# A change to a kernel

A Trainium2 kernel in Tile. Each change is traced through the code before it is run; then its result is given, and at the end why.

## The inputs

From the reference program:

~~~python
D_MODEL = 2048
BATCH = 1
SEQ = 256
DEPTH = 4
N_MIXERS = 3
RMS_EPS = 1e-6
RWKV_HEAD_DIM = 64
RWKV_HEADS = D_MODEL // RWKV_HEAD_DIM
DECAY_LORA = 96
AAA_LORA = 96
MV_LORA = 64
RWKV_LN_EPS = 64e-5
ATT_HEAD_DIM = 128
DILATED_CONFIG = ((128, 1), (512, 4), (2048, 16))
ATT_GROUPS = len(DILATED_CONFIG)
ATT_HEADS_PER_GROUP = D_MODEL // (2 * ATT_HEAD_DIM)
ATT_BRANCH = ATT_HEADS_PER_GROUP * ATT_HEAD_DIM
ATT_QKV = 3 * ATT_GROUPS * ATT_BRANCH
ATT_BLOCK = 128
ROPE_THETA = 500000.0
ROPE_DIM = ATT_HEAD_DIM // 4
POOL_WINDOWS = (2, 4, 8, 16)
POOL_WIDTH = D_MODEL
POOL_GROUP = POOL_WIDTH // len(POOL_WINDOWS)
DEPTH_2 = 2
EPS = 1e-6
GRID_W = 64
HEAD_DIM = 128
ATTN_HEADS = D_MODEL // 256
KV_HEADS = max(1, ATTN_HEADS // 4)
ATTN_WIDTH = ATTN_HEADS * HEAD_DIM
KV_WIDTH = KV_HEADS * HEAD_DIM
Q_BLOCK = 128
ROPE_THETA_2 = 10000.0
ROPE_HALF = HEAD_DIM // 2
LRU_WIDTH = D_MODEL // 2
LRU_BLOCKS = 8
LRU_BLOCK = LRU_WIDTH // LRU_BLOCKS
LRU_C = 8.0
CONV_W = 4
def setup_inputs(seed=0):
    out = dict(first_inputs(seed))
    for name, value in second_inputs(seed + 1).items():
        if name != "x":
            out[name + "_2"] = value
    return out
def setup_inputs(seed=0):
    import zlib
    import numpy as np
    out = dict(_drawn_inputs(seed))
    spreads = {}
    factors = {'a_w1': 8.0,
     'a_w2': 8.0,
     'a_lnx_b': 3.488,
     'a_v0': 21.453,
     'b_qn_w': 6.572,
     'b_kn_w': 6.23,
     'q_norm_gain_2': 8.0,
     'k_norm_gain_2': 8.0,
     'lru_ba_2': 5.103,
     'lru_bx_2': 2.967,
     'a_v1': 8.0,
     'a_v2': 7.338}
    for name, (base, spread) in spreads.items():
        noise = np.random.default_rng([zlib.crc32(name.encode()), seed]).standard_normal(out[name].shape)
        drawn = base * np.exp(spread * noise) if base else spread * noise
        out[name] = __import__('jax').numpy.asarray(drawn.astype(out[name].dtype))
    for name, factor in factors.items():
        out[name] = (out[name] * factor).astype(out[name].dtype)
    return out
~~~

## The kernel

This version passes the check below. Parts that the changes do not touch are left out, as marked.

~~~python
import math
from contextlib import ExitStack, contextmanager
import numpy as np
import concourse.bass as bass
import concourse.bacc as bacc
import concourse.tile as tile
from concourse import mybir
from concourse.bass_utils import run_bass_kernel_spmd
F32 = mybir.dt.float32
FR = mybir.dt.float32r
I32 = mybir.dt.int32
AF = mybir.ActivationFunctionType
OP = mybir.AluOpType
AX = mybir.AxisListType
PSUM = bass.MemoryType.PSUM
DRAM = bass.MemoryType.DRAM
T = 256
D = 2048
PRIO = 1000
ORDER = mybir.DependencyInfo(mybir.DependencyClass.NoSync, mybir.DependencyReason.DATA)
C0 = math.exp(-0.5)
PERIOD = 40.0
VEC_SPEC = [
# ... lines 24 to 27 left out
VOFF = {}
# ... lines 29 to 32 left out
NVEC = _o
# ... lines 34 to 60 left out
CONSTS, COFF = make_consts()
# ... lines 62 to 65 left out
        row = []
# ... lines 67 to 80 left out
TABLES = make_tables()
KEPT = {"wr": 3, "wh": 5, "wl": 5, "ah": 4, "al": 4, "q4": 8, "z": 4, "xr": 3, "ssq": 2, "jk": 1, "rs_v": 2, "rstd": 2, "hrstd": 2}
BANKS = {True: {"ps": 2, "tp": 2, "gm": 2, "gy": 2}, False: {"ps": 4, "tp": 2, "gm": 2}}
class State:
    def __init__(self):
        self.acts = [None] * 4
        self.h = [None] * 4
        self.xx = [None] * 4
        self.rstd = self.hr = None
        self.rb = None
class Builder:
    def __init__(self, tc, ctx, I, out):
        self.tc, self.nc, self.ctx, self.I, self.out = tc, tc.nc, ctx, I, out
# ... lines 94 to 96 left out
        self.sb1 = e(tc.tile_pool(name="sb1", bufs=1))
        for tag, n in KEPT.items():
            self.pools[tag] = e(tc.tile_pool(name="p_" + tag, bufs=n))
        self.dram = e(tc.tile_pool(name="dr", bufs=1, space=DRAM))
        self.cst = self.sb1.tile([128, CONSTS.shape[1]], F32, name="cst")
        self.vec = self.sb1.tile([128, NVEC], F32, name="vec")
        self.omka = self.sb1.tile([128, 32], F32, name="omka")
        self.ident = self.c("ident")
        self.mhalf = self.sb1.tile([128, 16], F32, name="mhalf")
        self.nc.gpsimd.memset(self.mhalf, -0.5)
# ... lines 107 to 114 left out
    def layer(self):
        with ExitStack() as st:
            self.lctx, self.lpools = st, {}
            yield
            self.lctx, self.lpools = None, None
    def spawn(self, gen, after=0.0):
        self.seq += 1
        self.tasks.append([self.now + after, self.seq, gen])
    def _run(self):
        t = min(self.tasks, key=lambda a: (a[0], a[1]))
        self.tasks.remove(t)
        self.now = max(self.now, t[0])
        try:
            dt = next(t[2])
        except StopIteration:
            return
        t[0] = max(t[0], self.now - 1.0) + dt
        self.tasks.append(t)
    def pump(self, us):
        self.now += us
        end = self.now
        while self.tasks and min(a[0] for a in self.tasks) <= end:
            self._run()
    def urgent(self, gen):
        while True:
            with self.tc.high_priority(offset=PRIO):
                dt = next(gen, None)
            if dt is None:
                return
            yield dt
    def drain(self, cond=None):
        while self.tasks and not (cond and cond()):
            self._run()
        assert cond is None or cond()
    def pe(self, us):
        self.now += us
    def c(self, n):
        o, w = COFF[n]
        return self.cst[:, o:o + w]
    def v(self, name, row, tiles, ft):
        o = VOFF[name] + row * tiles + ft
        return self.vec[:, o:o + 1]
    def t(self, tag, shape, dt=F32, bufs=2):
        if tag in KEPT:
            assert bufs in (2, KEPT[tag]), tag
            return self.pools[tag].tile(shape, dt, name=tag)
        if tag not in self.lpools:
            self.lpools[tag] = self.lctx.enter_context(
                self.tc.tile_pool(name="p_" + tag, bufs=bufs, reuse_waits="tile"))
        return self.lpools[tag].tile(shape, dt, name=tag)
    def p(self, tag, shape=(128, 512)):
        key = "psum_" + tag
        if key not in self.lpools:
            for a, n in self.banks.items():
                self.lpools["psum_" + a] = self.lctx.enter_context(
                    self.tc.tile_pool(name="q_" + a, bufs=n, space=PSUM, reuse_waits="tile"))
        return self.lpools[key].tile(list(shape), F32, name="q" + tag)
    def tp(self):
        return self.p("tp", (128, 2, 256))
    def gm(self, shape=(128, 512)):
        return self.p("gm", shape)
    def split(self, hi, lo, src, eng=None):
        cast = self.nc.scalar.copy(hi, src)
        (eng or self.nc.vector).tensor_tensor(lo, src, hi.bitcast(F32), OP.subtract)
        return cast
    def weights(self, src, shape):
# ... lines 181 to 185 left out
        for k in range(2):
# ... lines 187 to 189 left out
            if self.wcount < 6 and self.opening is not None:
                self.tc.add_manual_dep(cast.ins, self.opening.ins.name, ORDER, reason="the first layer's input comes first")
        return hi, lo
    def act_pair(self):
        return self.t("ah", [128, 4, 256], FR, 4), self.t("al", [128, 4, 256], FR, 4)
    def proj(self, w, col0, n, acts, consume, chunks=None, after=None, bank="ps"):
        nc = self.nc
        chunks = list(range(len(acts))) if chunks is None else list(chunks)
        pts = [self.p(bank) for _ in range(2)]
        for c in chunks:
            self.drain(lambda: acts[c] is not None)
            ah, al = acts[c]
            for j in range(2):
                r0 = c * 512 + j * 256
                wh, wl = self.weights(w[r0:r0 + 256, col0:col0 + n].rearrange("(k p) n -> p k n", p=128), [128, 2, n])
                for k in range(2):
# ... lines 206 to 208 left out
                    for t in range(2):
                        o = pts[t][:, :n]
                        sl = slice(t * 128, t * 128 + 128)
                        nn = n
                        for u, v, x in ((ah, wh, 0), (ah, wl, 1), (al, wh, 2)):
                            for c1 in range(0, n, nn):
                                cs = slice(c1, c1 + nn)
                                nc.tensor.matmul(o[:, cs], u[:, kk, sl], v[k][:, cs], start=st and x == 0 and c1 == 0, stop=sp and x == 2, skip_group_check=True)
                    if not sp:
                        self.pump(1.29)
            if after and c in after:
# ... lines 220 to 222 left out
    def to_fm(self, src, nft, consume):
        nc = self.nc
        for fp in range(nft // 2):
            q = self.tp()
            for f in range(2):
                for t in range(2):
                    nc.tensor.transpose(q[:, f, t * 128:t * 128 + 128],
                                        src[:, t, (fp * 2 + f) * 128:(fp * 2 + f) * 128 + 128], self.ident)
            self.pe(0.43)
            consume(fp, q)
            yield 0.9
    def acts_from(self, src, box, c, scale=None):
        nc = self.nc
        hi, lo = self.act_pair()
        def consume(fp, q):
            if scale is None:
                self.split(hi[:, fp * 2:fp * 2 + 2], lo[:, fp * 2:fp * 2 + 2], q)
                return
            for f in range(2):
                ft = fp * 2 + f
                nc.scalar.activation(hi[:, ft], q[:, f], AF.Copy, scale=scale(ft))
                nc.vector.scalar_tensor_tensor(lo[:, ft], q[:, f], scale(ft), hi[:, ft].bitcast(F32),
                                               OP.mult, OP.subtract)
        yield from self.to_fm(src, 4, consume)
        box[c] = (hi, lo)
    def rsqrt(self, v, n, pre="rq"):
        y = self.t(pre + "_y", [128, 2 if pre == "rq" else 16], F32, 2)[:, :n]
        self.nc.gpsimd.tensor_tensor(y, v, self.mhalf[:, 0:n], OP.pow)
        return y
    def row_ssq(self, g):
        nc = self.nc
        if g == 0:
            self.ssq = self.t("ssq", [128, 2, 4], F32, 2)
        junk = self.t("jk", [128, 512], F32, 1)
        for t in range(2):
            nc.scalar.activation(junk, self.x[g][:, t], AF.Square, accum_out=self.ssq[:, t, g:g + 1])
    def row_rstd(self, eps=1e-6):
        nc = self.nc
        v = self.t("rs_v", [128, 2], F32, 2)
        nc.vector.tensor_reduce(v, self.ssq, AX.X, OP.add)
        nc.vector.tensor_scalar(v, v, 1.0 / D, eps, op0=OP.mult, op1=OP.add)
        r = self.t("rstd", [128, 2], F32, 2)
        nc.gpsimd.tensor_tensor(r, v, self.mhalf[:, 0:2], OP.pow)
        hr = self.t("hrstd", [128, 2], F32, 2)
        nc.vector.tensor_scalar(hr, r, 0.5, None, op0=OP.mult)
        return r, hr
    def bcast(self, ap1d, tag, n, bufs=2):
        tl = self.t(tag, [128, n], F32, bufs)
        self.nc.sync.dma_start(tl, bass.AP(tensor=ap1d.tensor, offset=ap1d.offset, ap=[[0, 128], [1, n]]))
        return tl
    def load_x(self, xin, first):
        nc, I = self.nc, self.I
# ... lines 275 to 279 left out
        for g in range(4):
            self.x[g] = self.t("q4", [128, 2, 512], F32, 8)
            nc.sync.dma_start(self.x[g], self.xd[g].rearrange("(t p) n -> p t n", p=128))
            if g == 0:
                nc.sync.dma_start(self.cst, I["consts"])
                nc.sync.dma_start(self.vec, I["vecs"])
        o = VOFF["a_k_a"]
# ... lines 287 to 290 left out
    def prep(self, st, g):
        gen = self._prep(st, g, self.following)
        return self.urgent(gen) if g == 3 and self.following not in (0, 3) else gen
    def _prep(self, st, g, li):
        if li in (0, 3):
            yield from self.prep_rwkv(st, g, li)
        elif li in (1, 2, 4, 5):
            name, row = ("norm_w", li) if li < 4 else ("norm_gain_2", li - 4)
            yield from self.acts_from(self.x[g], st.acts, g, lambda ft: self.v(name, row, 16, g * 4 + ft))
            if g == 3:
                st.rstd, st.hr = self.row_rstd()
        else:
            yield from self.finish(st, g, li)
    def w_out(self, w, outs, chunks, last=True):
        nc = self.nc
        self.uid += 1
        store = not last or self.following in (0, 1, 2, 3, 4, 5)
        xd = [self.dram.tile([256, 512], F32, name="xd%d_%d" % (self.uid, g)) for g in range(4)] if store else None
        if last:
# ... lines 310 to 320 left out
            def add(pts, xt=xt, g=g):
                for t in range(2):
                    nc.vector.tensor_tensor(xt[t], pts[t], xt[t], OP.add)
                    if store:
                        nc.sync.dma_start(xd[g][t * 128:t * 128 + 128, :], xt[t])
                if last:
                    self.row_ssq(g)
# ... lines 328 to 340 left out
    def w_out_rwkv(self, w, outs):
        nc = self.nc
        self.uid += 1
        xd = [self.dram.tile([256, 512], F32, name="xd%d_%d" % (self.uid, g)) for g in range(4)]
# ... lines 345 to 348 left out
        def add(pts, g, last):
            for t in range(2):
                nc.vector.tensor_tensor(xs[g][:, t], pts[t], xs[g][:, t], OP.add)
                if last:
                    nc.sync.dma_start(xd[g][t * 128:t * 128 + 128, :], xs[g][:, t])
            if last:
                self.row_ssq(g)
# ... lines 356 to 358 left out
        for g in range(4):
# ... lines 360 to 363 left out
            if g == 3:
                for i in range(3):
                    self.spawn(self.prep(self.nxt, i))
            self.proj(w, g * 512, 512, outs, lambda pts, g=g: add(pts, g, True), None if g == 0 else (3,), None, ("ps", "gy")[g % 2])
        self.spawn(self.prep(self.nxt, 3), 1.0)
        self.xd = xd
    def finish(self, st, g, li):
        nc = self.nc
        o = self.x[g]
        dst = self.out.rearrange("(t p) n -> p t n", p=128)
        if li is None:
            nc.sync.dma_start(dst[:, :, g * 512:g * 512 + 512], o)
            return
        gn = self.bcast(self.I["final_gain_2"][g * 512:g * 512 + 512], "fin", 512, 2)
        nc.gpsimd.tensor_tensor(o, o, gn.unsqueeze(1).to_broadcast([128, 2, 512]), OP.mult)
        yield 1.0
        if g == 3:
            rstd, _ = self.row_rstd()
            for i in range(4):
                for t in range(2):
                    if i % 2 == t:
                        nc.scalar.activation(self.x[i][:, t], self.x[i][:, t], AF.Copy, scale=rstd[:, t:t + 1])
                    else:
                        nc.vector.tensor_scalar(self.x[i][:, t], self.x[i][:, t], rstd[:, t:t + 1], None, op0=OP.mult)
                nc.sync.dma_start(dst[:, :, i * 512:i * 512 + 512], self.x[i])
    def prep_rwkv(self, st, g, li):
        nc = self.nc
        hc = self.t("q4", [128, 4, 256], F32, 8)
        def consume(fp, q):
            for f in range(2):
                ft = fp * 2 + f
                w = self.v("norm_w", li, 16, g * 4 + ft)
                if f:
                    nc.vector.tensor_scalar(hc[:, ft], q[:, f], w, None, op0=OP.mult)
                else:
                    self.opening = nc.scalar.activation(hc[:, ft], q[:, f], AF.Copy, scale=w)
        yield from self.to_fm(self.x[g], 4, consume)
        st.h[g] = hc
        if g < 3:
            return
        while any(h is None for h in st.h):
            yield 0.5
        with self.tc.high_priority(offset=PRIO):
            st.rstd, _ = self.row_rstd()
            dg = self.t("kk", [128, 2, 128], F32, 1)
            for t in range(2):
                nc.vector.tensor_scalar(dg[:, t], self.ident, st.rstd[:, t:t + 1], None, op0=OP.mult)
            q = self.tp()
            for t in range(2):
                nc.tensor.matmul(q[:, 0, t * 128:t * 128 + 128], self.c("ones"), dg[:, t], start=True, stop=True)
            self.pe(0.44)
            rb = self.t("kkb", [128, 256], F32, 1)
            nc.scalar.copy(rb, q[:, 0])
        st.rb = rb
    def opened(self, st, u, after):
        nc = self.nc
        c, a = u // 2, u % 2
        if a == 0:
            st.xx[c] = self.t("q4", [128, 4, 256], F32, 8)
        s = slice(a * 2, a * 2 + 2)
        h, xx = st.h[c][:, s], st.xx[c][:, s]
        ins = nc.vector.tensor_tensor(h, h, st.rb.unsqueeze(1).to_broadcast([128, 2, 256]), OP.mult)
        if after is not None:
            self.tc.add_manual_dep(ins.ins, after.ins.name, ORDER, reason="mixes that the stream waits for come first")
        eng = nc.gpsimd if c else nc.vector
        eng.tensor_tensor(xx[:, :, 1:256], h[:, :, 0:255], h[:, :, 1:256], OP.subtract)
        eng.tensor_scalar(xx[:, :, 0:1], h[:, :, 0:1], -1.0, None, op0=OP.mult)
    def rwkv(self, ia, li):
        nc, I = self.nc, self.I
        st = self.nxt
        self.banks = BANKS[True]
        def mixed(m, j, c, a):
            for f in range(2):
                ft = a * 2 + f
                mu = self.v("a_mu", ia * 6 + j, 16, c * 4 + ft)
                ins = nc.vector.scalar_tensor_tensor(m[:, f], st.xx[c][:, ft], mu, st.h[c][:, ft], OP.mult, OP.add)
            return ins
        kept = [self.dram.tile([128, 4, 2, 4, 256], F32, name="mix%d_%d" % (ia, j)) for j in range(4)]
        def keep(j, c, pair):
            for i in range(2):
                nc.sync.dma_start(kept[j][:, c, i], pair[i].bitcast(F32))
        def mix(j, box, c):
            hi, lo = self.act_pair()
            for a in range(2):
                m = self.t("e2", [128, 2, 256], F32, 7)
                mixed(m, j, c, a)
                self.split(hi[:, a * 2:a * 2 + 2], lo[:, a * 2:a * 2 + 2], m)
            keep(j, c, (hi, lo))
            box[c] = (hi, lo)
            yield 0.0
        def first_mix(j, box):
            while st.rb is None:
                yield 0.3
            self.opened(st, 0, None)
            self.opened(st, 1, None)
            pair = None
            for u in range(8):
                c, a = u // 2, u % 2
                pair = pair if a else self.act_pair()
                m = self.t("e2", [128, 2, 256], F32, 7)
                last = mixed(m, j, c, a)
                if u < 6:
                    self.opened(st, u + 2, last)
                s = slice(a * 2, a * 2 + 2)
                self.split(pair[0][:, s], pair[1][:, s], m)
                if a:
# ... lines 470 to 472 left out
        def keep_g():
            for c in range(4):
                hl = self.t("GM", [128, 2, 4, 256], FR, 3)
                for a in range(2):
                    m = self.t("e2", [128, 2, 256], F32, 7)
                    mixed(m, 3, c, a)
                    s = slice(a * 2, a * 2 + 2)
                    self.split(hl[:, 0, s], hl[:, 1, s], m)
                    yield 3.0
                keep(3, c, (hl[:, 0], hl[:, 1]))
        def again(j, box, c):
            hi, lo = self.act_pair()
            for i, d in enumerate((hi, lo)):
                nc.sync.dma_start(d.bitcast(F32), kept[j][:, c, i])
            box[c] = (hi, lo)
            yield 0.0
        def lora_w(w1, n):
            w1 = w1.rearrange("(k p) n -> p k n", p=128)
            ws = []
            for a in range(2):
                raw = self.t("wr", [128, 8, n], F32, 3)
                nc.sync.dma_start(raw, w1[:, a * 8:a * 8 + 8])
                hi, lo = self.t("z", [128, 8, n], FR, 4), self.t("z", [128, 8, n], FR, 4)
                self.split(hi, lo, raw)
                ws.append((hi, lo))
            return ws
        def lora_mm(q, ws, c, ah, al):
            wh, wl = ws[c // 2]
            for f in range(4):
                k = (c % 2) * 4 + f
                nc.tensor.matmul(q, wh[:, k], ah[:, f], start=(c == 0 and f == 0), stop=False)
                nc.tensor.matmul(q, wh[:, k], al[:, f], start=False, stop=False)
                nc.tensor.matmul(q, wl[:, k], ah[:, f], start=False, stop=(c == 3 and f == 3))
            self.pe(1.3)
        def lora_fin(q, n, tag, func):
            hd = self.t(tag, [n + 1, 256], F32, 1)
            nc.scalar.activation(hd[0:n], q, func)
            nc.gpsimd.memset(hd[n:n + 1], 1.0)
            hid[tag] = hd
        hid = {}
        def lora(j, w1, n, tag, func):
# ... lines 514 to 519 left out
            for c in range(4):
# ... lines 521 to 525 left out
                for f in range(4):
                    nc.tensor.matmul(q, ws[c // 2][:, (c % 2) * 4 + f], ms[f // 2][:, f % 2], start=(c == 0 and f == 0),
                                     stop=(c == 3 and f == 3))
                self.pe(1.72)
            lora_fin(q, n, tag, func)
        def lora_v(box):
            ws = lora_w(I["a_v1"][ia - 1], 64)
            q = self.gm()[0:64, 0:256]
            for c in range(4):
                while box[c] is None:
                    yield 1.0
                lora_mm(q, ws, c, *box[c])
                yield 2.0
            lora_fin(q, 64, "hv", AF.Copy)
        def spill(dst):
            def consume(pts):
                for t in range(2):
                    s = self.t("st", [128, 512], F32, 2)
                    nc.scalar.copy(s, pts[t])
                    nc.sync.dma_start(dst[t * 128:t * 128 + 128, :], s)
            return consume
        scr = {}
        for nm in "krv":
            scr[nm] = [self.dram.tile([256, 512], F32, name="%s%d_%d" % (nm, ia, g)) for g in range(4)]
        if ia == 0:
            self.vfirst = scr["v"]
        S = self.S = {"scr": scr, "hid": hid, "done": [False] * 8, "gate": [False] * 4, "chunks": [False] * 8, "inv": [False] * 8, "rec": [False] * 8, "ops": [False] * 8, "z": [None] * 4, "g": [None] * 4}
# ... lines 553 to 580 left out
        for g in range(4):
            def gate(pts, g=g):
                if S["z"][g] is None:
                    S["z"][g] = self.t("z", [128, 2, 512], F32, 4)
                zt = S["z"][g]
                for hb in range(2):
                    cs = slice(hb * 256, hb * 256 + 256)
                    if not S["done"][g * 2 + hb]:
                        for t in range(2):
                            nc.scalar.activation(zt[:, t, cs], pts[t][:, cs], AF.Tanh, scale=0.5)
# ... lines 591 to 599 left out
        def acts(c):
            while not (S["done"][2 * c] and S["done"][2 * c + 1]):
                yield 1.0
            yield from self.acts_from(S["z"][c], outs, c)
# ... lines 604 to 607 left out
    def rwkv_blocks(self, ia):
        S = self.S
        for b in range(8):
            while not S["g"][b // 2] or "hv" not in S["hid"] or (b > 0 and not S["ops"][b - 1]):
                yield 1.0
            self.spawn(self.urgent(self.rwkv_block(ia, b)))
            yield PERIOD
    def rwkv_block(self, ia, b):
        nc, I, S = self.nc, self.I, self.S
# ... lines 617 to 620 left out
        def load(t, src):
            nc.sync.dma_start(t, src[g][:, o:o + 256].rearrange("(t p) n -> p t n", p=128))
            return t
        def tmp():
            return self.t("e2", B2, F32, 7)
        def lora2(w2, n):
            wt = self.t("lw", [n + 1, 256], F32, 2 - (ia > 0))
            nc.sync.dma_start(wt, w2[:, c0:c0 + 256])
            return wt
# ... lines 630 to 649 left out
        def lora_out(wt, hid):
            q = self.p("tp", (128, 2, 256))
            for f in range(2):
                nc.tensor.matmul(q[:, f], wt[:, f * 128:f * 128 + 128], hid, start=True, stop=True)
            self.pe(0.9)
            s = tmp()
            nc.scalar.activation(s, q, AF.Tanh, scale=0.5)
            nc.scalar.activation(s, s, AF.Copy, scale=0.5, bias=0.5)
            return s
# ... lines 659 to 661 left out
        if ia > 0:
            yield 1.5
            q = self.p("tp", (128, 2, 256))
            for t in range(2):
                nc.tensor.matmul(q[:, t], hv[:, t * 128:t * 128 + 128], v2, start=True, stop=True)
            self.pe(0.9)
            th = tmp()
            nc.scalar.activation(th, q, AF.Tanh, scale=0.5)
# ... lines 670 to 691 left out
        yield 6.0
        while b > 2 and not S["chunks"][b - 3]:
            yield 1.0
        AR = self.t("q4", [128, 2, 4, 128], F32, 8)
        BK = self.t("q4", [128, 2, 4, 128], F32, 8)
        def slot(tl, f, outer):
            v = tl[:, f].rearrange("p c n -> p (c n)").rearrange("p (q n) -> p q n", n=256)
            if outer != bool(f):
                return v.rearrange("p q (a n) -> p q a n", n=64)[:, :, 0:4:3, :]
            return v[:, :, 64:192].rearrange("p q (a n) -> p q a n", n=64)
        def v4(tl, f):
            return tl[:, f].rearrange("p (q a n) -> p q a n", a=2, n=64)
        def e4(tl, f, lo):
            return tl[:, f * 4:f * 4 + 4].rearrange("p (q a) n -> p q a n", a=2)[:, :, :, lo:lo + 64]
        def fm(src):
            q = self.p("tp", (128, 2, 256))
            for f in range(2):
                for t in range(2):
                    nc.tensor.transpose(q[:, f, t * 128:t * 128 + 128], src[:, t, f * 128:f * 128 + 128], self.ident)
            self.pe(0.43)
            return q
        qk = fm(kt)
        kf = tmp()
        for f in range(2):
            ka = b * 2 + f
            nc.scalar.activation(kf[:, f], av[:, f], AF.Identity, scale=self.v("a_k_a", ia, 16, ka),
                                 bias=self.omka[:, ia * 16 + ka:ia * 16 + ka + 1])
        k2 = tmp()
        nc.vector.tensor_tensor(k2, kf, qk, OP.mult)
        for f in range(2):
            nc.gpsimd.tensor_tensor(slot(BK, f, True), v4(k2, f), e4(en, f, 0), OP.mult)
        yield 1.5
        qr = fm(rt)
        pr = tmp()
        nc.vector.tensor_tensor(pr, qr, k2, OP.mult)
        for f in range(2):
            nc.vector.tensor_tensor(slot(AR, f, True), v4(qr, f), e4(ep, f, 1), OP.mult)
        yield 2.0
        qkk = fm(kk)
        for f in range(2):
            nc.vector.tensor_tensor(slot(AR, f, False), v4(qkk, f), e4(ep, f, 0), OP.mult)
        ka_ = tmp()
        nc.vector.scalar_tensor_tensor(ka_, qkk, -1.0, av, OP.mult, OP.mult)
        for f in range(2):
            nc.gpsimd.tensor_tensor(slot(BK, f, False), v4(ka_, f), e4(en, f, 0), OP.mult)
        S["ops"][b] = True
        rkc = self.t("rkc", [128, 2, 2], F32, 2)
        nc.gpsimd.tensor_tensor(rkc, self.c("half").unsqueeze(1).to_broadcast([128, 2, 2]),
                                self.vec[:, VOFF["a_r_k"] + ia * 16 + b * 2:VOFF["a_r_k"] + ia * 16 + b * 2 + 2]
                                .unsqueeze(2).to_broadcast([128, 2, 2]), OP.mult)
        yield 3.0
        qb = self.p("tp", (128, 512))
        for t in range(2):
            for f in range(2):
                nc.tensor.matmul(qb[:, t * 4 + f * 2:t * 4 + f * 2 + 2], pr[:, f, t * 128:t * 128 + 128], rkc[:, f],
                                 start=True, stop=True)
        self.pe(0.9)
        bon = self.t("bon", [128, 8], F32, 2)
        nc.scalar.copy(bon, qb[:, 0:8])
        GM = self.t("GM", [128, 4, 4, 128], F32, 3)
        gmask = self.c("gmask")
        for f in range(2):
            qs = [self.p("tp", (128, 4, 128)) for _ in range(2)]
            for c in range(4):
                for hp in range(2):
                    rs = slice(hp * 64, hp * 64 + 64)
                    nc.tensor.matmul(qs[hp][:, c], BK[rs, f, c], AR[rs, f, c], start=True, stop=True)
            self.pe(0.9)
            for hp in range(2):
                nc.vector.tensor_tensor(GM[:, f * 2 + hp].rearrange("p (q a) n -> p q (a n)", a=2),
                                        qs[hp].rearrange("p (q a) n -> p q (a n)", a=2),
                                        gmask[:, f * 128:f * 128 + 256].unsqueeze(1).to_broadcast([128, 2, 256]), OP.mult)
            yield 1.0
        half = (slice(0, 64), slice(64, 128))
        while b > 0 and not S["rec"][b - 1]:
            yield 1.0
        GM2 = GM.rearrange("p h (q a) n -> p (h q) a n", a=2)
        Md = self.t("Md", [128, 32, 8], F32, 1)
        for i in range(4):
            rs = slice(i * 32, i * 32 + 32)
            for f in range(2):
                us = slice(f * 4, f * 4 + 4)
                nc.scalar.copy(Md[rs, :, us].rearrange("p c u -> p u c"), GM2[rs, us, (1 - i // 2) ^ f, rs])
        Mc = self.t("Mc", [128, 16, 8], F32, 1)
        odd = self.c("odd16")
        nc.scalar.activation(Mc, Md[:, 0:16], AF.Copy, scale=odd[:, 0:1])
        nc.vector.scalar_tensor_tensor(Mc, Md[:, 16:32], odd[:, 1:2], Mc, OP.mult, OP.add)
        Xc = self.t("Xc", [128, 16, 8], F32, 1)
        nc.scalar.copy(Xc, self.c("i16").unsqueeze(2).to_broadcast([128, 16, 8]))
        yield 1.0
        def shuffled(r):
            mb = self.t("mb", [128, 16, 8], F32, 3)
            nc.vector.stream_shuffle(mb[:, 0:15 - r], Mc[:, r + 1:16], [r] * 16 + [r + 16] * 16)
            return mb
        nb = shuffled(0)
        for r in range(15):
            n, mb = 15 - r, nb
            nc.vector.tensor_tensor(mb[:, 0:n], mb[:, 0:n], Xc[:, r:r + 1].to_broadcast([128, n, 8]), OP.mult)
            if r < 14:
                nb = shuffled(r + 1)
            nc.vector.tensor_tensor(Xc[:, r + 1], Xc[:, r + 1], mb[:, 0], OP.add)
            if n > 1:
                nc.vector.tensor_tensor(Xc[:, r + 2:16], Xc[:, r + 2:16], mb[:, 1:n], OP.add)
            if r % 4 == 3:
                yield 1.6
        S["rec"][b] = True
        while b > 1 and not S["chunks"][b - 2]:
            yield 1.0
        BV = self.t("q4", [128, 8, 128], F32, 8)
        BT, vs = BV[:, 0:6], BV[:, 6:8]
        for par in range(2):
            nc.scalar.copy(vs[half[1 - par]], vt[half[par], :, 128:256])
        def v(c, f):
            pq, par = c // 2, c % 2
            return vs[half[1 - par], pq] if f else vt[half[par], pq, 0:128]
        AV = self.t("AV", [128, 4, 2, 64], F32, 2)
        q = self.gm((128, 4, 2, 64))
        for c in range(4):
            par = c % 2
            for hp in range(2):
                for f in range(2):
                    hh, to = f * 2 + hp, (1 - par ^ f) * 64
                    nc.tensor.matmul(q[half[1 - par ^ f], c, hp], GM[half[par ^ f], hh, c, to:to + 64],
                                     v(c, f)[:, hp * 64:hp * 64 + 64], start=True, stop=True)
        self.pe(1.3)
        nc.scalar.copy(AV, q)
        for f in range(2):
            q = self.gm((128, 4, 128))
            for c in range(3):
                nc.tensor.transpose(q[:, c], BK[:, f, c], self.ident)
            self.pe(0.32)
            nc.scalar.copy(BT[:, f * 3:f * 3 + 3], q[:, 0:3])
        yield 1.0
        while b > 0 and not S["inv"][b - 1]:
            yield 0.5
        X = self.t("X", [128, 8, 64], F32, 2)
        def product(L, R):
            q = self.gm((128, 8, 64))
            for u in range(8):
                for par in range(2):
                    rs = slice(par * 64, par * 64 + 64)
                    nc.tensor.matmul(q[rs, u], L(u, par, rs), R[rs, u], start=True, stop=True)
            self.pe(1.7)
            return q
        nc.vector.tensor_tensor(X.rearrange("p u (i c) -> p u i c", c=16), Xc.rearrange("p c u -> p u c").unsqueeze(2).to_broadcast([128, 8, 4, 16]),
# ... lines 837 to 839 left out
        def transposed():
            Y = self.t("Y", [128, 8, 64], F32, 1)
            nc.vector.transpose(Y.rearrange("p u n -> p (u n)"), X.rearrange("p u n -> p (u n)"))
            return Y
        Y = transposed()
        q1 = product(lambda u, par, rs: GM2[rs, u, (1 - par) ^ (u // 4), rs], Y)
        R = self.t("W", [128, 8, 64], F32, 1)
        nc.vector.tensor_tensor(R, q1, self.c("off16").unsqueeze(1).to_broadcast([128, 8, 64]), OP.mult)
        yield 0.8
        q2 = product(lambda u, par, rs: R[rs, u], X)
        nc.vector.tensor_tensor(X, q2, X, OP.add)
        yield 0.8
        Y = transposed()
        lo, hi = [slice(0, 32), slice(64, 96)], [slice(32, 64), slice(96, 128)]
        def blocks(k, m, L, R, dst):
            q = self.gm((128, 8, 32))
            for u in range(8):
                for par in range(2):
                    nc.tensor.matmul(q[m[par], u], L(u, par), R(u, par), start=True, stop=True)
            self.pe(0.6)
            nc.scalar.copy(dst(0), q[m[0]])
            nc.vector.tensor_copy(dst(1), q[m[1]])
        R = self.t("W", [128, 8, 64], F32, 1)
# ... lines 863 to 868 left out
        S["inv"][b] = True
        while b > 0 and not S["chunks"][b - 1]:
            yield 1.0
        yield 1.0
        rows = self.bcast(I["a_rows"][ia, b, 256:768], "rows", 512, 1)
        lnw, lnb = rows[:, 0:256], rows[:, 256:512]
        yt = self.t("yt", B2, F32, 2)
        st = None
        for c in range(4):
            pq, par = c // 2, c % 2
            kr, ar = [half[par ^ f] for f in range(2)], [half[1 - par ^ f] for f in range(2)]
            to = [(par ^ f) * 64 for f in range(2)]
            gy = self.p("gy", (128, 8, 64))
            UV = self.t("uv", [128, 256], F32, 2)
            for f in range(2):
                nc.scalar.copy(UV[kr[f], f * 128:f * 128 + 128], v(c, f))
            first = c == 0
            if first:
                G = AV[:, 0:1].to_broadcast([128, 2, 2, 64])
            else:
                for f in range(2):
                    nc.tensor.matmul(gy[:, f * 2:f * 2 + 2], AR[:, f, c], st[:, f], start=(f == 0), stop=(f == 1))
                self.pe(0.45)
                G = self.t("G", [128, 2, 2, 64], F32, 1)
                nc.vector.tensor_tensor(G, gy[:, 0:4].rearrange("p (f h) n -> p f h n", f=2),
                                        AV[:, c:c + 1].to_broadcast([128, 2, 2, 64]), OP.add)
                yield 0.5
            for hp in range(2):
                for f in range(2):
                    nc.tensor.matmul(gy[ar[f], 4 + hp], X[ar[f], (f * 2 + hp) * 2 + pq], G[ar[f], f, hp],
                                     start=first, stop=True, skip_group_check=True)
            self.pe(0.3)
            for f in range(2):
                (nc.vector.tensor_copy if f else nc.scalar.copy)(
                    UV[ar[f], f * 128:f * 128 + 128].rearrange("p (h n) -> p h n", n=64), gy[ar[f], 4:6])
            yield 0.5
            if c < 3:
                for hh in range(4):
                    f, hp = hh // 2, hh % 2
                    nc.tensor.matmul(gy[half[hp], 6 + f], BT[:, f * 3 + c, half[hp]], UV[:, hh * 64:hh * 64 + 64],
                                     start=first, stop=True, skip_group_check=True)
                self.pe(0.45)
                if first:
                    st = self.t("S", [128, 2, 2, 64], F32, 1)
                fdc = fdb[:, :, c].unsqueeze(3).to_broadcast([128, 2, 2, 64])
                zb = gy[:, 6:8].unsqueeze(2).to_broadcast([128, 2, 2, 64])
                if first:
                    nc.vector.tensor_tensor(st, zb, fdc, OP.mult)
# ... lines 917 to 919 left out
            for hh in range(4):
                f, hp = hh // 2, hh % 2
                nc.tensor.matmul(gy[kr[f], hh], GM[:, hh, c, to[f]:to[f] + 64], UV[:, hh * 64:hh * 64 + 64],
                                 start=first, stop=True, skip_group_check=True)
            self.pe(0.45)
            for f in range(2):
                (nc.vector.tensor_copy if f else nc.scalar.copy)(
                    yt[half[par], pq, f * 128:f * 128 + 128].rearrange("p (h n) -> p h n", n=64), gy[kr[f], f * 2:f * 2 + 2])
            yield 0.7
        S["chunks"][b] = True
# ... lines 930 to 947 left out
        yield 4.0
        if S["z"][g] is None:
            S["z"][g] = self.t("z", [128, 2, 512], F32, 4)
        z = S["z"][g][:, :, o:o + 256]
# ... lines 952 to 956 left out
    def evac(self, dst, pts, c0, n, rstd):
        for t in range(2):
            self.nc.scalar.activation(dst[:, t], pts[t][:, c0:c0 + n], AF.Copy, scale=rstd[:, t:t + 1])
    def silu_part(self, pts, hr, dst):
        nc = self.nc
        for t in range(2):
            nc.scalar.activation(dst[:, t], pts[t], AF.Tanh, scale=hr[:, t:t + 1])
            nc.vector.scalar_tensor_tensor(dst[:, t], dst[:, t], 1.0, pts[t], OP.add, OP.mult)
# ... lines 965 to 978 left out
    def log_sigmoid(self, x, shape, tag):
        nc = self.nc
        e = self.t(tag + "_e", shape, F32, 1)
        nc.vector.scalar_tensor_tensor(e, x, -1.0, x, OP.mult, OP.max)
        nc.scalar.activation(e, e, AF.Exp, scale=-1.0)
        lp = self.log1p_exp(e, shape, tag)
        nc.vector.scalar_tensor_tensor(lp, x, 0.0, lp, OP.min, OP.subtract)
        return lp
# ... lines 987 to 999 left out
        def consume(fp, q):
            nc.scalar.copy(dst[:, fp * 2:fp * 2 + 2], q)
# ... lines 1002 to 1004 left out
        nc, I = self.nc, self.I
# ... lines 1006 to 1031 left out
    def dilated(self):
        nc, I = self.nc, self.I
# ... lines 1034 to 1037 left out
        def rope(e, nh):
            r = e.rearrange("p t (h n) -> p t h n", n=128)[:, :, :, 0:32]
            cs = self.t("rp_c", [128, 2, 4, 32], F32, 2)
            sn = self.t("rp_s", [128, 2, 4, 32], F32, 2)
            nc.gpsimd.tensor_tensor(cs, r, tab[:, 0].unsqueeze(2).to_broadcast([128, 2, 4, 32]), OP.mult)
            nc.vector.tensor_tensor(sn, r, tab[:, 1].unsqueeze(2).to_broadcast([128, 2, 4, 32]), OP.mult)
            nc.vector.tensor_tensor(r[:, :, :, 0:16], cs[:, :, :, 0:16], sn[:, :, :, 16:32], OP.subtract)
            nc.vector.tensor_tensor(r[:, :, :, 16:32], cs[:, :, :, 16:32], sn[:, :, :, 0:16], OP.add)
        def attend(ready, qT, kT, vt, mk, ml, gi, O):
            while not (ready[0] and ready[1]):
                yield 0.5
            P = self.t("P", [128, 4, 384], F32, 2)
            q = self.gm((128, 4, 128))
            for h in range(4):
                nc.tensor.matmul(q[:, h], qT[:, h, 0:128], kT[:, h, 0:128], start=True, stop=True)
            self.pe(0.9)
            nc.vector.tensor_tensor(P[:, :, 0:128], q, mk[:, 0:128].unsqueeze(1).to_broadcast([128, 4, 128]), OP.add)
            for hp in range(2):
                q = self.gm((128, 2, 256))
                for a in range(2):
                    h = hp * 2 + a
                    nc.tensor.matmul(q[:, a], qT[:, h, 128:256], kT[:, h], start=True, stop=True)
                self.pe(0.9)
                nc.vector.tensor_tensor(P[:, hp * 2:hp * 2 + 2, 128:384], q,
                                        mk[:, 128:384].unsqueeze(1).to_broadcast([128, 2, 256]), OP.add)
                yield 1.0
# ... lines 1064 to 1073 left out
            PT = self.t("PT", [128, 3, 4, 128], F32, 1)
            for a in range(3):
                q = self.gm((128, 4, 128))
                for h in range(4):
                    nc.tensor.transpose(q[:, h], P[:, h, a * 128:a * 128 + 128], self.ident)
                self.pe(0.43)
                if a == 1:
                    nc.vector.tensor_copy(PT[:, a], q)
# ... lines 1082 to 1084 left out
            for t in range(2):
                q = self.gm((128, 4, 128))
                for h in range(4):
                    hs = slice(h * 128, h * 128 + 128)
                    if t == 0:
                        nc.tensor.matmul(q[:, h], PT[:, 0, h], vt[0][:, hs], start=True, stop=True)
                    else:
                        nc.tensor.matmul(q[:, h], PT[:, 1, h], vt[0][:, hs], start=True, stop=False)
                        nc.tensor.matmul(q[:, h], PT[:, 2, h], vt[1][:, hs], start=False, stop=True)
                self.pe(0.9 + 0.9 * t)
                nc.scalar.copy(O[gi][:, t], q.rearrange("p h n -> p (h n)"))
                yield 0.8
# ... lines 1097 to 1135 left out
                    def get(pts, i=i, dst=dst, gain=gains[i], ready=ready):
                        e = self.t("q4", [128, 2, 512], F32, 8)
                        self.evac(e, pts, 0, 512, st.rstd)
                        self.spawn(self.qk_fm(e, 4, gain, rope, dst, ready, i))
                    self.proj(w, i * 3072 + col, 512, st.acts, get)
                vt = [self.t("vt", [128, 512], F32, 4) for _ in range(2)]
                def vget(pts, vt=vt):
                    for t in range(2):
                        nc.scalar.activation(vt[t], pts[t], AF.Copy, scale=st.rstd[:, t:t + 1])
# ... lines 1145 to 1152 left out
        def finish(u, sl):
            while len(cflags[u]) < 4:
                yield 1.0
            om = comb[u][0]
            for t in range(2):
                nc.vector.scalar_tensor_tensor(om[:, t], om[:, t], st.hr[:, t:t + 1], sl[:, t], OP.mult, OP.mult)
            yield 1.5
            while len(late) < u:
                yield 1.0
            yield from self.acts_from(om, outs, u)
# ... lines 1163 to 1165 left out
            def gate(pts, u=u):
                sl = self.t("q4", [128, 2, 512], F32, 8)
                self.silu_part(pts, st.hr, sl)
                tails.append(finish(u, sl))
# ... lines 1170 to 1175 left out
        nc, I = self.nc, self.I
# ... lines 1177 to 1201 left out
        def group(j):
            y = self.t("z", [128, 2, 512], F32, 4)
            scale = self.bcast(I["c_scale"][0, j * 512:j * 512 + 512], "rows", 512, 2)
            def yget(pts):
                for t in range(2):
                    nc.vector.tensor_tensor(y[:, t], pts[t], scale, OP.mult)
            self.proj(I["c_w_grp"][0, j], 0, 512, diffs[j], yget)
            ys[j] = y
        outs = [None] * 4
        tails = []
        def tail(j, sl):
            yield 0.5
            for t in range(2):
                nc.vector.scalar_tensor_tensor(ys[j][:, t], ys[j][:, t], st.hr[:, t:t + 1], sl[:, t], OP.mult, OP.mult)
            while len(started) <= j:
                yield 1.0
            yield from self.acts_from(ys[j], outs, j)
        started = []
        def start(j):
            started.append(j)
            yield 0.0
        for j in range(4):
            def uget(pts, j=j):
                u = self.t("q4", [128, 2, 512], F32, 8)
                self.evac(u, pts, 0, 512, st.rstd)
                self.spawn(windows(j, u))
# ... lines 1228 to 1231 left out
            def gate(pts, j=j):
                sl = self.t("sl", [128, 2, 512], F32, 2)
                self.silu_part(pts, st.hr, sl)
                self.spawn(tail(j, sl))
# ... lines 1236 to 1241 left out
    def even(self):
        nc, I = self.nc, self.I
# ... lines 1244 to 1279 left out
        def kvget(pts):
            self.evac(vt, pts, 256, 256, st.rstd)
            e = self.t("q4", [128, 2, 256], F32, 8)
            self.evac(e, pts, 0, 256, st.rstd)
            self.spawn(self.qk_fm(e, 2, gk, rope, kT, ready, "k"))
        def attend(g, qT):
# ... lines 1286 to 1288 left out
            for hp in range(2):
                l = self.t("at_l", [128, 8], F32, 2)[:, 0:4]
                Ps = []
                for a in range(2):
# ... lines 1293 to 1300 left out
                    P = self.t("P", [128, 2, 256], F32, 3)
# ... lines 1302 to 1307 left out
                for a in range(2):
                    PT = self.t("PT", [128, 2, 256], F32, 3)
# ... lines 1310 to 1330 left out
            def conv(fp, q):
                nc.scalar.copy(xf[:, fp * 2:fp * 2 + 2], q)
                for f in range(2):
                    ft = fp * 2 + f
                    wc = [self.v("conv_w_2", j, 8, g * 4 + ft) for j in range(4)]
                    d, s = xc[:, ft], xf[:, ft]
                    nc.scalar.activation(d, q[:, f], AF.Identity, scale=wc[2], bias=self.v("conv_b_2", 0, 8, g * 4 + ft))
                    nc.vector.scalar_tensor_tensor(d[:, 2:], s[:, :-2], wc[0], d[:, 2:], OP.mult, OP.add)
                    nc.vector.scalar_tensor_tensor(d[:, 1:], s[:, :-1], wc[1], d[:, 1:], OP.mult, OP.add)
                    nc.vector.scalar_tensor_tensor(d[:, :-1], s[:, 1:], wc[3], d[:, :-1], OP.mult, OP.add)
# ... lines 1341 to 1388 left out
        def xget(g):
            def get(pts):
                xt = self.t("q4", [128, 2, 512], F32, 8)
                self.evac(xt, pts, 0, 512, st.rstd)
                self.spawn(lru(g, xt))
            return get
        def qget(g):
            def get(pts):
                qT = self.t("qT", [128, 4, 256], F32, 2)
                e = self.t("q4", [128, 2, 512], F32, 8)
                self.evac(e, pts, 0, 512, st.rstd)
                self.spawn(self.qk_fm(e, 4, gq, rope, qT, ready, g))
                self.spawn(attend(g, qT), 12.0)
            return get
# ... lines 1403 to 1409 left out
        def start(j):
            started.append(j)
            yield 0.0
        def tail_a(g, sl):
            while "o%d" % g not in ready:
                yield 1.0
            for t in range(2):
                nc.vector.scalar_tensor_tensor(att[g][:, t], att[g][:, t], st.hr[:, t:t + 1], sl[:, t], OP.mult, OP.mult)
            while len(started) <= g:
                yield 1.0
            yield from self.acts_from(att[g], outs, g)
        def tail_y(g, sl):
            for t in range(2):
                nc.gpsimd.tensor_scalar(sl[:, t], sl[:, t], st.hr[:, t:t + 1], None, op0=OP.mult)
            while len(started) <= 2 + g or "y%d" % g not in ready:
                yield 1.0
            hi, lo = self.act_pair()
            def cons(fp, q):
                s = slice(fp * 2, fp * 2 + 2)
                nc.vector.tensor_tensor(ys[g][:, s], q, ys[g][:, s], OP.mult)
                self.split(hi[:, s], lo[:, s], ys[g][:, s])
            yield from self.to_fm(sl, 4, cons)
            outs[2 + g] = (hi, lo)
        def gate(tail, g):
            def get(pts):
                sl = self.t("sl", [128, 2, 512], F32, 2)
                self.silu_part(pts, st.hr, sl)
                self.spawn(tail(g, sl))
            return get
# ... lines 1439 to 1444 left out
    def odd(self):
        nc, I = self.nc, self.I
# ... lines 1447 to 1449 left out
        G = {}
        md = self.dram.tile([8, 2, 256], F32, name="md")
# ... lines 1452 to 1455 left out
        one = self.t("od_1", [8, 256], F32, 1)
        nc.gpsimd.memset(one, 1.0)
        def gates():
# ... lines 1459 to 1498 left out
            M = self.t("gr3", [8, 2, 256], F32, 1)
# ... lines 1500 to 1520 left out
        def fm(key, e, dst, scale):
            def put(fp, q):
                nc.scalar.activation(dst[:, fp * 2:fp * 2 + 2], q, AF.Copy, scale=scale)
            yield 0.5
            yield from self.to_fm(e, 4, put)
            ready.add(key)
# ... lines 1527 to 1581 left out
                def get(pts, key=key, dst=dst, s=s, u=u):
                    e = self.t("q4", [128, 2, 512], F32, 8)
                    self.evac(e, pts, 0, 512, st.rstd)
                    self.spawn(fm((key, u), e, dst, s))
# ... lines 1586 to 1589 left out
                def vget(pts, vt=vt):
                    for t in range(2):
                        nc.scalar.activation(vt[:, t, :, 0:256], pts[t].rearrange("p (a n) -> p a n", n=256), AF.Copy,
                                             scale=st.rstd[:, t:t + 1])
# ... lines 1594 to 1597 left out
        def start(j):
            started.append(j)
            yield 0.0
# ... lines 1601 to 1617 left out
        def tail(g, sl):
            yield 0.5
            ht = hs[g]
            for t in range(2):
                nc.vector.scalar_tensor_tensor(ht[:, t], ht[:, t], st.hr[:, t:t + 1], sl[:, t], OP.mult, OP.mult)
            while len(started) <= g:
                yield 1.0
            yield from self.acts_from(ht, outs, g)
        for g in range(4):
            def oget(pts, g=g):
                ths = []
                for t in range(2):
                    th = self.t("th", [128, 512], F32, 4)
                    nc.scalar.activation(th, pts[t], AF.Tanh, scale=st.hr[:, t:t + 1])
                    ths.append(th)
                self.spawn(norm(g, ths))
            self.proj(w, 4096 + g * 512, 512, st.acts, oget)
        for g in range(4):
            def zget(pts, g=g):
                sl = self.t("sl", [128, 2, 512], F32, 2)
                self.silu_part(pts, st.hr, sl)
                self.spawn(tail(g, sl))
# ... lines 1640 to 1642 left out
INS = ["positions", "a_w_in", "a_w1", "a_a1", "a_v1", "a_w_out", "b_w_in", "b_qn_w", "b_kn_w", "b_w_out",
       "c_w_in", "c_w_grp", "c_scale", "c_w_out", "final_gain_2", "even_w_in_2", "even_w_out_2", "q_norm_gain_2",
       "k_norm_gain_2", "lru_wa_2", "lru_wx_2", "odd_w_in_2", "odd_gate_bias_2", "odd_norm_gain_2", "odd_w_out_2"]
def host_inputs(inputs):
    a = {n: np.ascontiguousarray(inputs[n]) for n in INS}
    a["x"] = np.ascontiguousarray(np.asarray(inputs["x"])[0])
    rows = [np.asarray(inputs[n]).reshape(r * t, 128) for n, r, t in VEC_SPEC]
    a["vecs"] = np.ascontiguousarray(np.concatenate(rows, 0).T)
    a["consts"] = CONSTS
    a.update(TABLES)
    for n, w, bias in (("a_w2x", "a_w2", "a_w0"), ("a_a2x", "a_a2", "a_a0"), ("a_v2x", "a_v2", "a_v0")):
        a[n] = np.ascontiguousarray(np.concatenate([np.asarray(inputs[w]), np.asarray(inputs[bias])[:, None]], 1))
    rows = [np.asarray(inputs[n]).reshape(2, 8, 1, 256) for n in ("a_k_k", "a_lnx_w", "a_lnx_b")]
    a["a_rows"] = np.ascontiguousarray(np.concatenate(rows, 2).reshape(2, 8, 768))
    return a
def build(nc, I, out, layers=(0, 1, 2, 3, 4, 5, 6)):
# ... lines 1659 to 1681 left out
def kernel(**inputs):
    arrays = host_inputs(inputs)
    nc = bacc.Bacc("TRN2", target_bir_lowering=False, num_devices=1, dynamic_dma_scratch_size=1024)
    I = {n: nc.dram_tensor(n, v.shape, mybir.dt.from_np(v.dtype), kind="ExternalInput").ap() for n, v in arrays.items()}
    out = nc.dram_tensor("out", (T, D), F32, kind="ExternalOutput").ap()
    build(nc, I, out)
    nc.finalize()
    r = run_bass_kernel_spmd(nc, [arrays], core_ids=[0])
    return r.results[0]["out"].reshape(1, T, D)
~~~

## The check

Each version is built for the chip and then run in the instruction-level simulator with its race detector on. The run must end, and the outputs must be finite and agree with the reference within bounds. A version can fail by a data race, a semaphore race, a deadlock, NaN or inf, wrong values, a read of memory that it has not written, or a refusal by the build. The simulator fills memory that was never written with NaN and refuses most reads of bytes that still belong to an earlier tile. Tile gives a tile its slot at its first write; tiles of one tag take their slots in the order in which the code first writes them, while other ready work may be reordered; a deadlock over slots is found when the kernel is built.

## Change 1, to the kernel above

~~~diff
--- before.py
+++ after.py
@@ -750,16 +750,21 @@
         nc.scalar.copy(bon, qb[:, 0:8])
         GM = self.t("GM", [128, 4, 4, 128], F32, 3)
         gmask = self.c("gmask")
+        turn = None
         for f in range(2):
-            qs = [self.p("tp", (128, 4, 128)) for _ in range(2)]
-            for c in range(4):
-                for hp in range(2):
-                    rs = slice(hp * 64, hp * 64 + 64)
-                    nc.tensor.matmul(qs[hp][:, c], BK[rs, f, c], AR[rs, f, c], start=True, stop=True)
-            self.pe(0.9)
-            for hp in range(2):
-                nc.vector.tensor_tensor(GM[:, f * 2 + hp].rearrange("p (q a) n -> p q (a n)", a=2),
-                                        qs[hp].rearrange("p (q a) n -> p q (a n)", a=2),
+            for cq in range(2):
+                q = self.p("tp", (128, 2, 2, 128))
+                for a in range(2):
+                    c = cq * 2 + a
+                    for hp in range(2):
+                        rs = slice(hp * 64, hp * 64 + 64)
+                        mm = nc.tensor.matmul(q[:, hp, a], BK[rs, f, c], AR[rs, f, c], start=True, stop=True)
+                        if turn is not None:
+                            self.tc.add_manual_dep(mm.ins, turn.ins.name, ORDER, reason="the halves of the rows take turns")
+                        turn = mm
+                self.pe(0.3)
+                nc.vector.tensor_tensor(GM[:, f * 2:f * 2 + 2, cq * 2:cq * 2 + 2].rearrange("p h a n -> p h (a n)"),
+                                        q.rearrange("p h a n -> p h (a n)"),
                                         gmask[:, f * 128:f * 128 + 256].unsqueeze(1).to_broadcast([128, 2, 256]), OP.mult)
             yield 1.0
         half = (slice(0, 64), slice(64, 128))
~~~

### Trace

1. Going through the diff, which is a single hunk in `rwkv_block`:
   - `turn = None` is new and holds the last matmul instruction.
   - `qs = [self.p("tp", (128, 4, 128)) for _ in range(2)]` becomes `q = self.p("tp", (128, 2, 2, 128))`, one tile per `cq`. The tag is still `tp`, whose pool has 2 buffers.
   - The matmul's output changes from `qs[hp][:, c]` to `q[:, hp, a]`, with `c = cq * 2 + a`. The operands `BK[rs, f, c]` and `AR[rs, f, c]` are unchanged.
   - `add_manual_dep(mm.ins, turn.ins.name, ORDER, ...)` is new and links each matmul to the one before it.
   - `self.pe(0.3)` runs twice per `f` in place of one `self.pe(0.9)`.
   - The VectorE multiply now writes `GM[:, f * 2:f * 2 + 2, cq * 2:cq * 2 + 2]` from the whole `q`.

2. Size of `q`. 2·2·128 fp32 values are 512, or 2048 bytes per partition, which is exactly one 2 KiB bank. `q[:, hp, a]` starts at column hp·256 + a·128: 0 and 128 for hp = 0, 256 and 384 for hp = 1. Each matmul writes 128 columns and none crosses the bank. No PSUM space is added, because the pool and its count stay the same.

3. Slots. Per `f` the old code held two `tp` tiles at once. The new code takes one for cq = 0 and one for cq = 1, each read by one multiply and then released. There are four first writes per block, as before, in code order. The multiply waits only for matmuls and for the `GM` slot, and `GM` is still obtained once per block from 3 buffers. No slot cycle is formed.

4. Do the values land in the right places of `GM`? For f = 0, cq = 0 the written slice is heads 0 and 1 with c = 0 and 1, and q[hp, a] holds BK·AR for half hp and chunk a. For f = 1, cq = 1 it is heads 2 and 3 with c = 2 and 3. The old code viewed `GM[:, f*2+hp]` as (q a) with c = 2q + a, so both name the same element.

5. Is the mask still aligned? The old mask `gmask[:, f*128:f*128+256]` covered (a n) and was repeated over the pair index q. The new one covers (a n) and is repeated over h. At c = 3, a is 1 in both, so the same 128 mask columns apply. All three operands are [128, 2, 256]: output `p h (a n)`, where a has step 128 and n step 1 and so merge; `q` merged likewise; and the broadcast mask. One tensor input lies in PSUM and the mask in SBUF, which is legal for VectorE.

6. Accumulation bits. Every matmul has `start=True, stop=True`, and no later matmul adds onto one of these regions. Clearing the bank's bits touches no data, so the eight products of a bank row survive one another. The flags do no harm.

7. The manual dependencies. For f = 0, cq = 0 the order is (a0,hp0), (a0,hp1), (a1,hp0), (a1,hp1), each linked to the one before. `turn` is not reset, so the first matmul of cq = 1 follows the last of cq = 0, and f = 1 follows f = 0. All links point backwards in code order, as do the tile reuse waits, so no cycle arises. The kind is `ORDER = mybir.DependencyInfo(mybir.DependencyClass.NoSync, ...)`: an ordering edge without synchronization. Both ends are on TensorE, so it fixes the issue order on that queue and places no completion wait.

8. Which rows of the array does each matmul use? `rs = slice(hp * 64, hp * 64 + 64)`, so hp = 0 reads partitions 0–63 and hp = 1 reads 64–127 for both operands. These are two different row tiles, at rows 0 and 64. The output `q[:, hp, a]` spans all 128 partitions for both.
   - Old code: hp = 0 wrote `qs[0]` and hp = 1 wrote `qs[1]`, which are two live tiles and so two banks.
   - New code: hp = 0 writes columns 0–127 and hp = 1 writes columns 256–383 of the same bank, in all four quadrants.

9. Can the two be in flight together? The Trainium skill's page on the PSUM buffer says that different row tiles may not access one bank at the same time, that the hardware does not arbitrate, and that software must synchronize. It reports that two TensorE writes from different row tiles of one tiling mode into one bank × quadrant raise the collision error at four or more fp32 columns per matmul, and here there are 128. The TensorE page says that matmuls on different row groups run concurrently, starting about 4 ns apart, although they start and end in program order.

10. Does anything close this gap? Step 7's edge gives (a0,hp0) before (a0,hp1) in the queue, which is precisely the order that still permits overlap. Tile's tracking of a bank gives two TensorE instructions only queue order, and that is not enough across row tiles. The column ranges are disjoint, but a conflict goes by bank and quadrant. `self.pe(0.3)` only advances a planning clock and emits no instruction. Between the two matmuls nothing waits on a semaphore. The suspicion therefore stands: at every change of hp within one `q`, two row tiles write one bank unordered. First trip: (a0,hp0) against (a0,hp1). Middle: (a1,hp0) follows (a0,hp1) with the same clash. Last trip, f = 1, cq = 1: (a1,hp1) after (a1,hp0), again the same.

11. Do neighbouring matmuls show that such sharing is tolerated? `product` writes `q[rs, u]` with rows `rs`, so the two row tiles reach different quadrants. The `AV` matmuls read `GM[half[par ^ f], ...]` and write `half[1 - par ^ f]`, so different rows again mean different output halves. The `UV` solve writes `gy[ar[f], 4 + hp]` from rows `ar[f]`. In each, the row tiles sharing a bank keep to separate quadrants, and the changed lines do not.

12. Remaining places. `GM` is fully written: 2 `f` × 2 `cq` × 2 heads × 2 chunks = 16 blocks of 128. Its readers, among them `Md`, `AV` and the y products, see the same bytes. `BK` and `AR` are written before these matmuls by the `slot` lines, as before. `half` and what follows are untouched.

13. Weighing. Layout, mask, slots and flags hold. The one fault is met at the second matmul of the first block and recurs in every block: two row tiles write one PSUM bank and the same quadrants, with only a queue-order edge between them. Whatever the schedule, the edge itself keeps the two in order and places no completion wait. The forecast is a report of a race on that PSUM bank, ahead of any value comparison.

Verdict before the run: it fails with a data race (chance of passing: 10 in 100).

### Result

The version failed with a data race.

~~~text
PsumBankConflict: PSUM bank conflict (core 0): PE WRITE(qtp_1808) and the earlier PE WRITE(qtp_1808) both use PSUM bank 3, partitions 0-31, and nothing orders them: the earlier instruction is PE instruction #486 and engine PE is only synchronized with PE instructions through #479. PSUM collision: two Tensor Engine matmuls from different row tiles (stationary operands at SBUF partitions 0 and 64, tiling mode 64x128) write the same PSUM bank quadrant (partitions 0-127 and 0-127) without ordering. The PE array runs different row tiles of one tiling mode concurrently; on trn2 this is NRT error 1004 (PSUM_COLLISION) at 4 or more fp32 columns per matmul and silently wrong sums at 1-2 columns.
Prior Instruction I-1809 :  PE Matmult wait:S[Pool_49]>=25 out=[dt.float32@qtp_1808_set:[[512, 128], [1, 128]]] in=[dt.float32@q4_1710_set:[[1024, 64], [1, 128]], dt.float32@q4_1711_set:[[1024, 64], [1, 128]]] start_tensor_calc=True stop_tensor_calc=True tile_size=(64, 128) tile_position=(0, 0) 
Current Instruction I-1810 :  PE Matmult out=[dt.float32@qtp_1808_set+256:[[512, 128], [1, 128]]] in=[dt.float32@q4_1710_set+65536:[[1024, 64], [1, 128]], dt.float32@q4_1711_set+65536:[[1024, 64], [1, 128]]] start_tensor_calc=True stop_tensor_calc=True tile_size=(64, 128) tile_position=(64, 0) 
~~~

## Why change 1 failed

Another version passed the same check. Against the failing version:

~~~diff
--- before.py
+++ after.py
@@ -414,6 +414,9 @@
             self.pe(0.44)
             rb = self.t("kkb", [128, 256], F32, 1)
             nc.scalar.copy(rb, q[:, 0])
+            idle = self.p("gy")
+            for _ in range(5):
+                nc.tensor.matmul(idle, self.ident, self.cst[:, 0:512], start=True, stop=True, skip_group_check=True)
         st.rb = rb
     def opened(self, st, u, after):
         nc = self.nc
@@ -750,21 +753,16 @@
         nc.scalar.copy(bon, qb[:, 0:8])
         GM = self.t("GM", [128, 4, 4, 128], F32, 3)
         gmask = self.c("gmask")
-        turn = None
         for f in range(2):
-            for cq in range(2):
-                q = self.p("tp", (128, 2, 2, 128))
-                for a in range(2):
-                    c = cq * 2 + a
-                    for hp in range(2):
-                        rs = slice(hp * 64, hp * 64 + 64)
-                        mm = nc.tensor.matmul(q[:, hp, a], BK[rs, f, c], AR[rs, f, c], start=True, stop=True)
-                        if turn is not None:
-                            self.tc.add_manual_dep(mm.ins, turn.ins.name, ORDER, reason="the halves of the rows take turns")
-                        turn = mm
-                self.pe(0.3)
-                nc.vector.tensor_tensor(GM[:, f * 2:f * 2 + 2, cq * 2:cq * 2 + 2].rearrange("p h a n -> p h (a n)"),
-                                        q.rearrange("p h a n -> p h (a n)"),
+            qs = [self.p("tp", (128, 4, 128)) for _ in range(2)]
+            for c in range(4):
+                for hp in range(2):
+                    rs = slice(hp * 64, hp * 64 + 64)
+                    nc.tensor.matmul(qs[hp][:, c], BK[rs, f, c], AR[rs, f, c], start=True, stop=True)
+            self.pe(0.9)
+            for hp in range(2):
+                nc.vector.tensor_tensor(GM[:, f * 2 + hp].rearrange("p (q a) n -> p q (a n)", a=2),
+                                        qs[hp].rearrange("p (q a) n -> p q (a n)", a=2),
                                         gmask[:, f * 128:f * 128 + 256].unsqueeze(1).to_broadcast([128, 2, 256]), OP.mult)
             yield 1.0
         half = (slice(0, 64), slice(64, 128))
~~~

The changed lines put the products of both row halves into one PSUM tile. `rs = slice(hp * 64, hp * 64 + 64)` makes the stationary operand start at SBUF partition 0 for hp = 0 and 64 for hp = 1, so the two matmuls are different row tiles. `q[:, hp, a]` writes all 128 partitions of one bank for both: columns 0–127 for the first, and 256–383 for the second, the `+256` in the message. The message names this pair, I-1809 and I-1810, on bank 3.

The manual edge is `ORDER`, whose class is `NoSync`. It fixes queue order but waits for no completion: PE was synchronized with itself only through #479, while the earlier matmul is #486.

The restored `qs = [self.p("tp", (128, 4, 128)) for _ in range(2)]` gives each row half its own live tile, hence its own bank. Within one such tile all matmuls then share a row tile. This cures the fault rather than silencing the check.

A chip would be harmed too. The Trainium skill's page on PSUM says software must synchronize row tiles that share a bank, and reports error 1004 for row tiles of one tiling mode in one bank × quadrant at four or more fp32 columns per matmul; here there are 128. This program on a chip: not run.

The trace in hindsight. The forecast was right, by the real cause. Steps 8 to 10 decided it: row tiles at 0 and 64, one bank, an edge without synchronization.

Step 6 is false at "the eight products of a bank row survive one another": each new `q` receives four products, two values of `a` times two of `hp`, and the eight of one `f` are spread over two tiles. The slip does not touch its conclusion about the flags. Step 13 stands; step 10 already counts the clash at every change of hp within one `q`.

The result settles step 10's doubt: the checker takes the `NoSync` edge as no ordering, and disjoint columns do not help. Step 11's neighbours were not named in the message.

To carry over. When matmuls whose operands start at different SBUF partitions (0 and 64 here) are packed into one PSUM tile, check whether their outputs share a bank and quadrant: disjoint columns and a `NoSync` edge do not order different row tiles.
